# A change to a kernel

A Trainium2 kernel in raw Bass. Each change is traced through the code before it is run; then its result is given, and at the end why.

## The inputs

From the reference program:

~~~python
D_MODEL = 1024
BATCH = 1
SEQ = 1024
DEPTH = 1
N_MIXERS = 2
N_ATTN_LAYERS = (DEPTH + N_MIXERS - 1) // N_MIXERS
N_CONV_LAYERS = DEPTH // N_MIXERS
HEAD_DIM = 64
N_Q_HEADS = D_MODEL // HEAD_DIM
N_KV_HEADS = 4
GQA_GROUP = N_Q_HEADS // N_KV_HEADS
WINDOW = 128
Q_DIM = N_Q_HEADS * HEAD_DIM
KV_DIM = N_KV_HEADS * HEAD_DIM
QKV_DIM = Q_DIM + 2 * KV_DIM
NUM_BUCKETS = 32
MAX_EXACT = NUM_BUCKETS // 2
MAX_DISTANCE = 128
CONV_CHANNELS = D_MODEL
CONV_WIDTH = 31
N_EXPERTS = 32
TOP_K = 4
D_EXPERT = D_MODEL
SWIGLU_LIMIT = 7.0
SWIGLU_ALPHA = 1.702
EXPERT_BLOCK = 128
NORM_EPS = 1e-5
NEG_INF = -1e30
kernel_name = "hybrid_swa_conformer_moe_adaln"
_drawn_inputs = setup_inputs
def setup_inputs(seed: int = 0) -> dict:
    key = jax.random.key(seed)
    ks = jax.random.split(key, 32)
    D, E, F = D_MODEL, N_EXPERTS, D_EXPERT
    nrm = lambda k, shape, s: jax.random.normal(k, shape, jnp.float32) * s
    return {
        "x": nrm(ks[0], (BATCH, SEQ, D), 1.0),
        "c": nrm(ks[1], (BATCH, D), 1.0),
        "w_mod": nrm(ks[2], (DEPTH, D, 6 * D), 0.5 * D ** -0.5),
        "b_mod": nrm(ks[3], (DEPTH, 6 * D), 0.02),
        "norm_mix_g": 1.0 + nrm(ks[4], (DEPTH, D), 0.02),
        "norm_ffn_g": 1.0 + nrm(ks[5], (DEPTH, D), 0.02),
        "attn_w_qkv": nrm(ks[6], (N_ATTN_LAYERS, D, QKV_DIM), D ** -0.5),
        "attn_b_qkv": nrm(ks[7], (N_ATTN_LAYERS, QKV_DIM), 0.02),
        "attn_w_o": nrm(ks[8], (N_ATTN_LAYERS, Q_DIM, D), Q_DIM ** -0.5),
        "attn_b_o": nrm(ks[9], (N_ATTN_LAYERS, D), 0.02),
        "attn_sinks": nrm(ks[10], (N_ATTN_LAYERS, N_Q_HEADS), 0.5),
        "rel_bias_table": nrm(ks[11], (NUM_BUCKETS, N_Q_HEADS), 0.5),
        "conv_w_in": nrm(ks[12], (N_CONV_LAYERS, D, 2 * CONV_CHANNELS), D ** -0.5),
        "conv_b_in": nrm(ks[13], (N_CONV_LAYERS, 2 * CONV_CHANNELS), 0.02),
        "conv_w_dw": nrm(ks[14], (N_CONV_LAYERS, CONV_WIDTH, CONV_CHANNELS), CONV_WIDTH ** -0.5),
        "conv_b_dw": nrm(ks[15], (N_CONV_LAYERS, CONV_CHANNELS), 0.02),
        "conv_ln_g": 1.0 + nrm(ks[16], (N_CONV_LAYERS, CONV_CHANNELS), 0.02),
        "conv_ln_b": nrm(ks[17], (N_CONV_LAYERS, CONV_CHANNELS), 0.02),
        "conv_w_out": nrm(ks[18], (N_CONV_LAYERS, CONV_CHANNELS, D), CONV_CHANNELS ** -0.5),
        "conv_b_out": nrm(ks[19], (N_CONV_LAYERS, D), 0.02),
        "router_w": nrm(ks[20], (DEPTH, D, E), D ** -0.5),
        "router_b": nrm(ks[21], (DEPTH, E), 0.01),
        "moe_w_in": nrm(ks[22], (DEPTH, E, D, 2 * F), D ** -0.5),
        "moe_b_in": nrm(ks[23], (DEPTH, E, 2 * F), 0.02),
        "moe_w_out": nrm(ks[24], (DEPTH, E, F, D), F ** -0.5),
        "moe_b_out": nrm(ks[25], (DEPTH, E, D), 0.02),
        "final_norm_g": 1.0 + nrm(ks[26], (D,), 0.02),
    }
def setup_inputs(seed=0):
    import zlib
    import numpy as np
    out = dict(_drawn_inputs(seed))
    spreads = {}
    factors = {'norm_mix_g': 8.0,
     'norm_ffn_g': 3.404,
     'attn_b_qkv': 6.055,
     'attn_b_o': 5.728,
     'attn_sinks': 59.876,
     'router_b': 21.902,
     'moe_b_in': 8.0,
     'moe_b_out': 41.676,
     'final_norm_g': 7.717}
    for name, (base, spread) in spreads.items():
        noise = np.random.default_rng([zlib.crc32(name.encode()), seed]).standard_normal(out[name].shape)
        drawn = base * np.exp(spread * noise) if base else spread * noise
        out[name] = __import__('jax').numpy.asarray(drawn.astype(out[name].dtype))
    for name, factor in factors.items():
        out[name] = (out[name] * factor).astype(out[name].dtype)
    return out
~~~

## The kernel

This version passes the check below. Parts that the changes do not touch are left out, as marked.

~~~python
import numpy as np
import concourse.bass as bass
from concourse import mybir
from contextlib import ExitStack
P = 128
D = 1024
SEQ = 1024
KT = D // P
TT = SEQ // P
HD = 64
NQ, NKV, GRP = 16, 4, 4
QKV = 1536
# ... lines 13 to 19 left out
RROW = 3 * P
# ... lines 21 to 27 left out
PIECE = 4096
NPIECE = 6
# ... lines 30 to 32 left out
MCOLS = 512
NMOD = 6 * D // MCOLS
V_BMOD, V_GMIX, V_GFFN, V_BQKV, V_BO, V_N = 0, 48, 56, 64, 76, 84
# ... lines 36 to 41 left out
def program(nc, x, c, w_mod, vecs, w_qkv, w_o, sinks, rel_table, router_w, router_b,
# ... lines 43 to 50 left out
    with ctx:
        def sb(name, shape, dt=f32):
            return ctx.enter_context(nc.sbuf_tensor(name, shape, dt))
        def sem(name):
            return ctx.enter_context(nc.semaphore(name))
        bias_rows_d = nc.dram_tensor("bias_rows_d", [NQ, P, RROW], f32).ap()
# ... lines 57 to 61 left out
        ring = sb("ring", [P, NPIECE * PIECE])
        xr = sb("xr", [P, TT, D])
        U = sb("U", [P, 18432])
        def piece(p):
            return ring[:, p * PIECE:(p + 1) * PIECE]
        wq = ring[:, 0:2 * PIECE].rearrange("p (k n) -> p k n", k=KT)
        wkv = piece(2).rearrange("p (k n) -> p k n", k=KT)
        hT = ring[:, 3 * PIECE:5 * PIECE].rearrange("p (k n) -> p k n", k=KT)
        attnT = hT
        wo = wq
        late = 2 * PIECE
        scores = ring[:, late:late + 2048].rearrange("p (b h n) -> p b h n", b=2, h=GRP)
        heads = ring[:, late + 2048:late + 2560].rearrange("p (b n) -> p b n", b=2)
        gated = ring[:, late + 2560:late + 3072]
        junk2 = ring[:, late + 3072:late + 3584].bitcast(mybir.dt.bfloat16)
        mask = ring[:, late + 3584:late + 3648].rearrange("p (t e) -> p t e", t=2)
        ids_f = ring[:, late + 3648:late + 3840]
        macc = ring[:, late + 3840:late + 4096].rearrange("p (t e) -> p t e", t=TT)
        probsT = ring[:, 5 * PIECE:5 * PIECE + 2048].rearrange("p (b n) -> p b n", b=2)
        gmB = ring[:, 5 * PIECE + 2048:5 * PIECE + 3072]
        gboB = ring[:, 5 * PIECE + 3072:6 * PIECE]
# ... lines 83 to 85 left out
        stages = [U[:, 0:PIECE], U[:, PIECE:2 * PIECE], piece(5), piece(3)]
        stage_of = [0, 1, 2, 3, 0, 1, 2, 0, 1, 2, 0, 1]
        mod_sum = U[:, 15872:16896].rearrange("p (b n) -> p b n", b=2)
        qT = U[:, 0:8192].rearrange("p (h m n) -> p h m n", h=2, m=KT)
        kT = U[:, 8192:12288].rearrange("p (g n) -> p g n", g=NKV)
# ... lines 91 to 101 stand in the diff
        xT = U[:, 6144:8192].rearrange("p (k n) -> p k n", k=KT)
        actT = U[:, 0:2048].rearrange("p (k n) -> p k n", k=KT)
        yT = U[:, 2048:4096].rearrange("p (k n) -> p k n", k=KT)
        ysb = U[:, 8192:10240].rearrange("p (b n) -> p b n", b=2)
# ... lines 106 to 130 left out
        col = [U[0:E, 18208 + n:18209 + n] for n in range(16)]
        keycol, rankcol, wcol, bcol, ovcol, nbcol, ostcol, endcol, incol, thrcol, ovrcol, tabcol, slotcol = col[0:13]
# ... lines 133 to 142 left out
        yg = ring[:, 0:NYG * TOPK * D].rearrange("p (b j n) -> p b j n", b=NYG, j=TOPK)
        outb = ring[:, 16384:18432].rearrange("p (b n) -> p b n", b=2)
        junk3 = ring[:, 18432:19456]
        ident = sb("ident", [P, P])
        ones = sb("ones", [P, P])
# ... lines 148 to 152 left out
        modT = sb("modT", [P, 48])
        cT = sb("cT", [P, KT])
        cS = sb("cS", [P, KT])
        cA = sb("cA", [P, KT])
        Am = sb("Am", [P, KT])
# ... lines 158 to 160 left out
        table = sb("table", [NBUCKET, NQ])
        sinkB = sb("sinkB", [P, NQ])
        nsink = sb("nsink", [P, NQ])
        ss = sb("ss", [P, 3 * TT + 2])
# ... lines 165 to 167 left out
        rstd = sb("rstd", [P, 3 * TT + 2])
# ... lines 169 to 199 left out
        def bank(b, n=1):
            return ps[:, 512 * b:512 * (b + n)]
        s_c = sem("c_loaded"); s_vec = sem("vecs_loaded")
        s_x = [sem(f"x_loaded{t}") for t in range(TT)]
        s_small = sem("bias_inputs_loaded"); s_bv = sem("v_bias_and_sinks_loaded"); s_router = sem("router_loaded")
        s_mod = [sem(f"mod_piece_loaded{b}") for b in range(4)]
        s_msum = sem("mod_summed"); s_modmm = sem("mod_product"); s_modT = sem("modT_ready")
        s_wkv = sem("wkv_loaded"); s_wq = sem("wq_loaded"); s_const = sem("constants_ready"); s_p = sem("pool_chain")
        s_v = sem("dve_chain"); s_a = sem("act_chain")
# ... lines 209 to 215 stand in the diff
        s_qkv = sem("qkv_product"); s_qa = sem("qkv_by_act"); s_qv = sem("qkv_by_dve"); s_kd = sem("k_doubled")
        s_wo = [sem(f"wo_loaded{z}") for z in range(2)]
        s_sc = sem("scores_product"); s_sadd = sem("scores_biased"); s_nm = sem("negmax_ready")
# ... lines 219 to 221 left out
        s_rec = sem("denominators_ready"); s_gt = sem("gated_ready"); s_dg = sem("diag_ready"); s_bc = sem("broadcast_product"); s_gB = sem("gates_broadcast"); s_xb = sem("x_plus_bias")
# ... lines 223 to 243 left out
        s_og = sem("overflow_rows_gathered"); s_ox = sem("overflow_rows_transposed"); s_oxT = sem("overflow_xT_ready")
        s_omm = sem("overflow_product"); s_ogr = sem("overflow_glu_ready"); s_osg = sem("overflow_sigmoid_ready")
        s_oact = sem("overflow_act_ready"); s_ome = sem("overflow_down_evacuated"); s_oyt = sem("overflow_y_transposed")
# ... lines 247 to 257 stand in the diff
            else:
                eng.wait_ge(s_qa, by_act.index(n) + 1)
        def o_start(t):
# ... lines 261 to 286 left out
        def _(sp):
# ... lines 288 to 290 left out
            def load_mod(n):
                earlier = [m for m in range(n) if stage_of[m] == stage_of[n]]
                if earlier:
                    sp.wait_ge(s_msum, earlier[-1] + 1)
                sp.dma_start(stages[stage_of[n]].rearrange("p (t n) -> p t n", t=KT), mod_v[n])\
# ... lines 296 to 325 stand in the diff
            for h in range(NQ):
                g, r = h // GRP, h % GRP
                place = g * GRP + (r % 2) * 2 + r // 2
                src = bass.AP(tensor=bias_rows_d.tensor, offset=h * P * RROW + P - 1, ap=[[RROW - 1, P], [1, 2 * P]])
                sp.dma_start(relT[:, place, :], src).then_inc(s_T, 16)
            wo_v = w_o.rearrange("(k p) n -> p k n", p=P)
            for z in range(2):
                sp.wait_ge(s_qkv, len(groups) + (z + 1) * KT)
# ... lines 334 to 337 left out
            def store_x1(t):
                sp.wait_ge(s_x1, 2 * t + 2)
                sp.dma_start(acc_d[t * P:(t + 1) * P, :], xr[:, t, :]).then_inc(s_x1d, 16)
            sp.wait_ge(s_x1, 2)
            for b in range(2):
                sp.dma_start(acc_d[SEQ + b * P:SEQ + (b + 1) * P, :], xr[:, 0, :]).then_inc(s_x1d, 16)
# ... lines 344 to 356 left out
            for r in range(E):
                e = sp.value_load(experts[:, r:r + 1], min_val=0, max_val=E - 1)
                for p in range(NPIECE):
                    if r:
                        sp.wait_ge(s_mm, (r - 1) * 16 + steps_to[p])
                    elif p == 1:
# ... lines 363 to 365 left out
            for t in range(TT):
                sp.dma_start(xr[:, t, :], acc_d[t * P:(t + 1) * P, :]).then_inc(s_x[t], 16)
            for t in range(TT):
                sp.wait_ge(s_ob, t + 1)
                sp.dma_start(out[t * P:(t + 1) * P, :], xr[:, t, :]).then_inc(s_st[t % 2], 16)
# ... lines 371 to 375 left out
            with sp.If(n_more >= 1):
# ... lines 377 to 384 left out
                for t in range(TT):
                    sp.dma_start(xr[:, t, :], acc_d[t * P:(t + 1) * P, :]).then_inc(s_x[t], 16)
# ... lines 387 to 392 left out
        def _(pool):
            pc = [0]
            def link(ins):
                pc[0] += 1
                ins.then_inc(s_p, 1)
# ... lines 398 to 403 stand in the diff
                               base=0, pattern=[[-1, P]], channel_multiplier=1)
            pool.affine_select(out=tri[:, :], in_=ones[:, :], compare_op=ALU.is_gt, fill=0.0,
                               base=0, pattern=[[1, P]], channel_multiplier=-1)
# ... lines 407 to 409 left out
            def rstd_of(first, n):
                link(pool.tensor_scalar(var[:, first:first + n], ss[:, first:first + n], 1.0 / D, EPS, ALU.mult, ALU.add))
                return pool.tensor_tensor(out=rstd[:, first:first + n], in0=var[:, first:first + n],
                                          in1=mhalf[:, 0:n], op=ALU.pow)
# ... lines 414 to 419 stand in the diff
            for n in range(TT):
                pool.wait_ge(s_sq2, n + 1)
                rstd_of(TT + n, 1).then_inc(s_rstd2, 1)
# ... lines 423 to 469 left out
            link(pool.tensor_scalar(var[0:n, at:at + 1], ss[0:n, at:at + 1], ss[0:n, at + 1:at + 2], EPS, ALU.add, ALU.add))
            pool.tensor_tensor(out=rstd[0:n, at:at + 1], in0=var[0:n, at:at + 1], in1=mhalf[0:n, 0:1], op=ALU.pow)\
# ... lines 472 to 524 left out
        def _(act):
# ... lines 526 to 530 left out
            act.dma_start(table[:, :], rel_table).then_inc(s_small, 16)
            act.dma_start(bucketR, bucket_rows).then_inc(s_small, 16)
            act.dma_start(fillR, window_fill).then_inc(s_small, 16)
            act.wait_ge(s_c, 16)
# ... lines 535 to 559 stand in the diff
                if kind == "k":
                    for z in range(2):
                        part = slice(64 * z, 64 * z + 64)
                        last = act.activation(kT[part, 2 * m + z, h * 512:h * 512 + 512], bank(n % 4)[part, :], ACT.Identity,
                                              bias=vecT[part, V_BQKV + 8 + m:V_BQKV + 9 + m])
                else:
                    if m == 0:
# ... lines 567 to 572 stand in the diff
                act.wait_ge(s_ptr, u + 1)
                if u >= 2:
                    act.wait_ge(s_pv, u - 1)
                src = bank(4).rearrange("p (h k n) -> p h k n", h=2, k=2)
                dst = probsT[:, u % 2, 0:512].rearrange("p (h k n) -> p h k n", h=2, k=2)
                lo_k = 0 if u // NKV else 1
                act.activation(dst[:, :, lo_k:, :], src[:, :, lo_k:, :], ACT.Copy).then_inc(s_pta, 1)
            def heads_evacuate(u):
                b, g = u // NKV, u % NKV
                act.wait_ge(s_ot, u + 1)
                act.activation(attnT[:, 2 * g:2 * g + 2, b * P:(b + 1) * P],
                               bank(6)[:, 0:256].rearrange("p (m n) -> p m n", m=2), ACT.Copy).then_inc(s_at, 1)
            def exps(u):
                z = 0 if u // NKV else P
                act.wait_ge(s_nm, u + 1)
                for r in range(GRP):
                    act.activation(scores[:, u % 2, r, z:], scores[:, u % 2, r, z:], ACT.Exp,
                                   bias=negm[:, u % 2, r:r + 1], accum_out=rs[:, u % 2, r:r + 1])
                act.activation(es[:, u % 2, :], dsk[:, u % 2, :], ACT.Exp).then_inc(s_exp, 1)
            def squares2(t):
# ... lines 593 to 595 left out
                act.activation(junk2, xr[:, t, :], ACT.Square, accum_out=ss[:, TT + t:TT + t + 1]).then_inc(s_sq2, 1)
            def h2_evacuate(t, h):
# ... lines 598 to 600 left out
                for k in range(4 * h, 4 * h + 4):
                    last = act.activation(h2T[:, t % 2, k, :], bank(2)[:, (k % 4) * P:(k % 4 + 1) * P], ACT.Identity,
                                          scale=Af[:, k:k + 1], bias=modT[:, 24 + k:25 + k])
                last.then_inc(s_h2a, 1)
            exps(0)
            for u in range(STEPS):
# ... lines 607 to 612 left out
                if u - 1 in q_late:
                    m, z = q_late[u - 1]
                    act.wait_ge(s_qkv, len(groups) + u)
                    act.activation(qT[:, 1, m, z * 256:z * 256 + 256], bank(7)[:, 0:256], ACT.Identity, scale=0.125,
                                   bias=bq8[:, m:m + 1])\
# ... lines 618 to 624 left out
            def rows_evacuate(r, q):
# ... lines 626 to 628 left out
                for k in range(q * each, (q + 1) * each):
                    at = k % each * (512 // each)
                    last = act.activation(xT[:, k, 0:n], bank(4 + q % 2)[:, at:at + n], ACT.Identity,
                                          scale=Af[:, k:k + 1], bias=modT[:, 24 + k:25 + k])
                last.then_inc(s_xT, 1)
            def final_squares(t):
                act.wait_ge(s_x[t], 32)
                if t:
                    act.wait_ge(s_sq3, t)
                act.activation(junk5, xr[:, t, :], ACT.Square, accum_out=ss[:, 16 + t:17 + t]).then_inc(s_sq3, 1)
            def slot(r):
                n = WIDTHS[r]
                for j in range(8):
                    act.wait_ge(s_gr, r * 8 + j + 1)
                    act.activation(sbuf_[:, j % 2, 0:n], gbuf[:, j % 2, 0:n], ACT.Sigmoid, scale=1.702)\
# ... lines 644 to 649 left out
                for m in range(8):
# ... lines 651 to 653 left out
                    act.activation(yT[:, m, 0:n], bank(m % 4)[:, 0:n], ACT.Identity, scale=modT[:, 40 + m:41 + m],
                                   bias=biasT[:, 16 + m, r:r + 1]).then_inc(s_me, 1)
# ... lines 656 to 665 left out
            for h in range(2):
                half = slice(h * 512, h * 512 + 512)
                act.wait_ge(s_ye, y_done[E - 1] + h + 1)
                act.activation(junk5[0:n, half], ysb[0:n, 0, half], ACT.Square, scale=D ** -0.5,
                               accum_out=ss[0:n, 3 * TT + h:3 * TT + h + 1]).then_inc(s_lsq, 1)
            act.wait_ge(s_over, 1)
            n_more = act.value_load(n_over, min_val=0, max_val=NOVER)
            with act.If(n_more >= 1):
                with act.Fori(0, NOVER) as i:
                    with act.If(i < n_more):
                        act.wait_ge(s_ox, i * 1 + 1)
                        for k in range(KT):
                            last = act.activation(xT[:, k, 0:P], bank(4 + k // 4)[:, k % 4 * P:(k % 4 + 1) * P], ACT.Identity,
                                                  scale=Af[:, k:k + 1], bias=modT[:, 24 + k:25 + k])
                        last.then_inc(s_oxT, 1)
                        for j in range(8):
                            act.wait_ge(s_ogr, i * 8 + j + 1)
                            act.activation(sbuf_[:, j % 2, 0:P], gbuf[:, j % 2, 0:P], ACT.Sigmoid, scale=1.702).then_inc(s_osg, 1)
                        for m in range(8):
                            act.wait_ge(s_omm, i * 16 + 8 + m + 1)
                            act.activation(yT[:, m, 0:P], bank(m % 4)[:, 0:P], ACT.Identity, scale=modT[:, 40 + m:41 + m],
                                           bias=bias_now[:, 16 + m:17 + m]).then_inc(s_ome, 1)
                for t in range(TT):
# ... lines 689 to 691 left out
                    act.activation(junk3, xr[:, t, :], ACT.Square, accum_out=ss[:, 16 + t:17 + t]).then_inc(s_sq3, 1)
        @block.vector
        def _(dve):
# ... lines 695 to 697 left out
                ins.then_inc(s_v, 1)
                dve.wait_ge(s_v, vc[0])
            dve.wait_ge(s_cs, 1)
# ... lines 701 to 706 stand in the diff
                dve.tensor_scalar(p_e[quarter, :], p_f[quarter, :], float(j * E), None, ALU.subtract)
            link(dve.tensor_copy(e_f[:, :], e_i))
            link(dve.tensor_copy(token_f[:, :], tok_i[:, :]))
            dve.tensor_scalar(token_f[:, :], token_f[:, :], 1.0, None, ALU.add)
# ... lines 711 to 716 stand in the diff
                                  in1=vecT[:, 4 * n:4 * n + 4], op=ALU.add).then_inc(s_modT, 1)
                dve.wait_ge(s_modT, n + 1)
            def mod_sum_of(n):
                b = stage_of[n]
                dve.wait_ge(s_mod[b], 16 * (stage_of[:n].count(b) + 1))
                if n >= 2:
                    dve.wait_ge(s_modmm, n - 1)
                w = stages[b].rearrange("p (t n) -> p t n", t=KT)
                link(dve.tensor_scalar(mod_sum[:, n % 2, :], w[:, 0, :], cA[:, 0:1], None, ALU.mult))
                for t in range(1, KT):
                    ins = dve.scalar_tensor_tensor(out=mod_sum[:, n % 2, :], in0=w[:, t, :], scalar=cA[:, t:t + 1],
                                                   in1=mod_sum[:, n % 2, :], op0=ALU.mult, op1=ALU.add)
                    if t < KT - 1:
# ... lines 730 to 754 stand in the diff
            for n, (kind, t, _) in enumerate(groups):
                if kind == "v":
# ... lines 757 to 762 stand in the diff
                        mod_sum_of(piece_n + 2)
# ... lines 764 to 775 stand in the diff
            dve.wait_ge(s_T, NQ * 16)
            def scores_in(u):
                b, g = u // NKV, u % NKV
# ... lines 779 to 784 left out
                dve.tensor_tensor(out=s, in0=src, in1=relT[:, g * GRP:(g + 1) * GRP, z:], op=ALU.add).then_inc(s_sadd, 1)
# ... lines 786 to 791 left out
            def probs_out(u):
# ... lines 793 to 799 left out
                link(dve.tensor_tensor(out=den[:, u % 2, :], in0=rs[:, u % 2, :], in1=es[:, u % 2, :], op=ALU.add))
                dve.reciprocal(rec[:, u % 2, :], den[:, u % 2, :]).then_inc(s_rec, 1)
            def heads_out(u):
# ... lines 803 to 808 left out
                by = rec[:, u % 2, :].rearrange("p (a r o) -> p a r o", a=2, o=1).to_broadcast([P, 2, 2, HD])
                dve.tensor_tensor(out=dst, in0=src, in1=by, op=ALU.mult).then_inc(s_o, 1)
            def residual(t, h):
# ... lines 812 to 816 left out
                dve.tensor_tensor(out=xr[:, t, cols], in0=xr[:, t, cols], in1=gated, op=ALU.add).then_inc(s_x1, 1)
            def norm2(t):
# ... lines 819 to 822 left out
                dve.tensor_scalar(xn2[:, t % 2, :], xr[:, t, :], rstd[:, TT + t:TT + t + 1], None, ALU.mult)\
                    .then_inc(s_xn2, 1)
            def choose(t):
# ... lines 826 to 828 left out
                link(dve.tensor_tensor(out=lg[:, :], in0=bank(3)[:, 0:E], in1=brB[:, :], op=ALU.add))
# ... lines 830 to 833 left out
                link(dve.tensor_tensor(out=onehot,
                                       in0=here.rearrange("p (j o) -> p j o", o=1).to_broadcast([P, TOPK, E]),
                                       in1=e_f[:, :].rearrange("p (o e) -> p o e", o=1).to_broadcast([P, TOPK, E]),
                                       op=ALU.is_equal))
                dve.tensor_reduce(out=mask[:, t % 2, :], in_=onehot.rearrange("p j e -> p e j"), axis=AX.X,
                                  op=ALU.add).then_inc(s_mask, 1)
                dve.wait_ge(s_mask, t + 1)
                if t:
                    dve.tensor_tensor(out=macc[:, t, :], in0=macc[:, t - 1, :], in1=mask[:, t % 2, :], op=ALU.add).then_inc(s_macc, 1)
# ... lines 843 to 848 left out
            def places(t):
                here = destf[:, t * TOPK:(t + 1) * TOPK]
                dve.wait_ge(s_rank, t + 1)
                link(dve.tensor_tensor(out=ohp[:, :, :], in0=onehot,
                                       in1=bank(3)[:, 0:E].rearrange("p (o e) -> p o e", o=1).to_broadcast([P, TOPK, E]),
                                       op=ALU.mult))
                link(dve.tensor_reduce(out=here, in_=ohp[:, :, :], axis=AX.X, op=ALU.add))
# ... lines 856 to 858 left out
            def add_list(t):
                dve.wait_ge(s_list, t + 1)
                src = bank(3)[:, 288:288 + IDS]
                if t:
                    ins = dve.tensor_tensor(out=ids_f, in0=src, in1=ids_f, op=ALU.add)
# ... lines 864 to 889 left out
            link(dve.scalar_tensor_tensor(out=junk4, in0=keyrow, scalar=keycol4, in1=ones[:, 0:E], op0=ALU.is_gt, op1=ALU.mult,
                                          accum_out=rankcol4))
# ... lines 892 to 900 left out
            for b, rows in ((0, P), (1, IDS - P)):
                link(dve.tensor_scalar(spare[:, b:b + 1], p_f[:, :], float(SEQ + 1 + b * P), None, ALU.add))
                link(dve.tensor_scalar(no_row[0:rows, b, :], bank(6)[0:rows, 32 * b:32 * b + 32], 0.0, spare[0:rows, b:b + 1],
                                       ALU.is_equal, ALU.mult))
                dve.scalar_tensor_tensor(out=sum_rows[0:rows, b, :], in0=no_row[0:rows, b, :], scalar=-1.0,
                                         in1=bank(6)[0:rows, 32 * b:32 * b + 32], op0=ALU.add, op1=ALU.add)
            link(dve.scalar_tensor_tensor(out=junk, in0=perm, scalar=1.0, in1=row_w[0:E, :], op0=ALU.mult, op1=ALU.mult,
                                          accum_out=wcol))
            dve.scalar_tensor_tensor(out=junk, in0=perm, scalar=1.0, in1=row_iota[0:E, 0:E], op0=ALU.mult, op1=ALU.mult,
                                     accum_out=slotcol)
            link(dve.scalar_tensor_tensor(out=destf[:, :], in0=eidx, scalar=float(SEQ), in1=destf[:, :], op0=ALU.mult, op1=ALU.add))
            link(dve.tensor_scalar(ovcol, cnt_col, wcol, 0.0, ALU.subtract, ALU.max))
            link(dve.tensor_scalar(nbcol, ovcol, 0.0, None, ALU.is_gt))
            for over in range(P, SEQ, P):
                ins = dve.scalar_tensor_tensor(out=nbcol, in0=ovcol, scalar=float(over), in1=nbcol, op0=ALU.is_gt, op1=ALU.add)
# ... lines 916 to 928 left out
            dve.tensor_scalar(dg[:, 2, :], ident[0:E, 0:E], ovrcol, None, ALU.mult).then_inc(s_dgs, 1)
# ... lines 930 to 954 left out
            def rows_gate(r):
                dve.wait_ge(s_gg, gathers[r + 1] * 16)
                for b, rows in blocks(r):
                    last = dve.scalar_tensor_tensor(out=junk_e[0:rows, b, :], in0=e_f[0:rows, :], scalar=rows3[0:rows, 0, r:r + 1],
                                                    in1=slot_gates[0:rows, b, :], op0=ALU.is_equal, op1=ALU.mult,
                                                    accum_out=gate[0:rows, b:b + 1])
                last.then_inc(s_gate, 1)
                dve.wait_ge(s_gate, r + 1)
            def rows_out(r, rounds):
                dve.wait_ge(s_sg_in, gathers[r + 1] * 16)
                for q, (b, h) in enumerate(y_rounds(r)):
# ... lines 966 to 970 left out
                    dve.scalar_tensor_tensor(out=half, in0=bank((4 if b else 6) + h)[0:rows, :], scalar=gate[0:rows, b:b + 1],
                                             in1=half, op0=ALU.mult, op1=ALU.add).then_inc(s_ye, 1)
            def slot(r):
                n = WIDTHS[r]
                def up(j):
                    dve.wait_ge(s_mm, r * 16 + j + 1)
                    dve.tensor_scalar(gbuf[:, j % 2, 0:n], bank(j % 4)[:, 0:n], biasT[:, j, r:r + 1], 7.0,
                                      ALU.add, ALU.min).then_inc(s_gr, 1)
                    dve.tensor_scalar(lbuf[j % 3][:, 0:n], bank(j % 4)[:, 256:256 + n], biasT[:, 8 + j, r:r + 1], -6.0,
                                      ALU.add, ALU.max).then_inc(s_je, 1)
# ... lines 981 to 994 left out
            def output_places():
                dve.tensor_copy(dest, destf[:, :])
                link(dve.tensor_tensor(out=oh_all[:, :, :],
                                       in0=eidx.rearrange("p (t o) -> p t o", o=1).to_broadcast([P, TT * TOPK, E]),
                                       in1=e_f[:, :].rearrange("p (o e) -> p o e", o=1).to_broadcast([P, TT * TOPK, E]),
# ... lines 1000 to 1002 left out
                link(dve.tensor_tensor(out=oh_val[:, :, :], in0=oh_all[:, :, :],
                                       in1=flat.rearrange("p (n o) -> p n o", o=1).to_broadcast([P, TT * TOPK, E]), op=ALU.mult))
                link(dve.tensor_reduce(out=all_gates, in_=oh_val.rearrange("p (t j) e -> p t e j", j=TOPK), axis=AX.X, op=ALU.add))
                dve.engine_nop().then_inc(s_yd, 1)
                for v in range(1, 3):
                    link(dve.tensor_tensor(out=oh_val[:, :, :], in0=oh_all[:, :, :],
                                           in1=rows3[:, v, :].rearrange("p (o e) -> p o e", o=1).to_broadcast([P, TT * TOPK, E]),
                                           op=ALU.mult))
                    link(dve.tensor_reduce(out=ysum[:, v, :], in_=oh_val[:, :, :], axis=AX.X, op=ALU.add))
                link(dve.tensor_tensor(out=inside, in0=destf[:, :], in1=ysum[:, 1, :], op=ALU.is_ge))
                dve.tensor_tensor(out=flat_o, in0=flat, in1=inside, op=ALU.mult)
                link(dve.tensor_tensor(out=ydf, in0=destf[:, :], in1=ysum[:, 2, :], op=ALU.add))
# ... lines 1015 to 1021 left out
            for t in range(TT):
                dve.wait_ge(s_rstd3, t + 1)
                dve.scalar_tensor_tensor(out=xr[:, t, :], in0=xr[:, t, :], scalar=rstd[:, 16 + t:17 + t],
# ... lines 1025 to 1030 left out
            dve.scalar_tensor_tensor(out=xg[0:n, 0, :], in0=ysb[0:n, 0, :], scalar=rstd[0:n, 3 * TT:3 * TT + 1], in1=fgB[0:n, :],
                                     op0=ALU.mult, op1=ALU.mult).then_inc(s_lob, 1)
            s_done = s_dg
# ... lines 1034 to 1038 left out
            def finish(t):
# ... lines 1040 to 1042 left out
                dve.scalar_tensor_tensor(out=outb[:, t % 2, :], in0=xr[:, t, :], scalar=rstd[:, 16 + t:17 + t],
# ... lines 1044 to 1046 left out
            with dve.If(n_more >= 1):
                with dve.Fori(0, NOVER) as i:
                    with dve.If(i < n_more):
# ... lines 1050 to 1052 left out
                        for j in range(8):
                            dve.wait_ge(s_omm, i * 16 + j + 1)
                            dve.tensor_scalar(gbuf[:, j % 2, 0:P], bank(j % 4)[:, 0:P], bias_now[:, j:j + 1], 7.0,
                                              ALU.add, ALU.min).then_inc(s_ogr, 1)
                            dve.tensor_scalar(lbuf[j % 3][:, 0:P], bank(j % 4)[:, 256:256 + P], bias_now[:, 8 + j:9 + j], -6.0,
                                              ALU.add, ALU.max)
# ... lines 1059 to 1067 left out
                for t in range(TT + 1):
                    if t < TT:
                        dve.wait_ge(s_x[t], 48)
                        dve.wait_ge(s_yg[t % NYG], 64 * (t // NYG + 1))
                        for j in range(TOPK):
                            ins = dve.scalar_tensor_tensor(out=xr[:, t, :], in0=yg[:, t % NYG, j, :],
                                                           scalar=gates_o[:, t, j:j + 1], in1=xr[:, t, :],
                                                           op0=ALU.mult, op1=ALU.add)
# ... lines 1076 to 1082 left out
        def _(pe):
            pe.wait_ge(s_const, 1)
            pe.wait_ge(s_vec, 16)
            pe.transpose(bank(6)[:, 0:V_N], vecr[:, :], ident[0:V_N, 0:V_N]).then_inc(s_vT, 1)
            def mod_products(n):
                if n == 0:
                    pe.wait_ge(s_vecT, 1)
                elif n >= 2:
                    pe.wait_ge(s_modT, n - 1)
                pe.wait_ge(s_msum, n + 1)
                for q in range(4):
# ... lines 1094 to 1121 stand in the diff
                                         start=(k == 0), stop=(k == KT - 1))
                    else:
                        w = wq if kind == "q" else wkv
# ... lines 1125 to 1137 stand in the diff
                    pe.wait_ge(s_sadd, u)
                for place in range(GRP):
                    r = head_at(place)
                    part = slice(64 * (r % 2), 64 * (r % 2) + 64)
# ... lines 1142 to 1146 left out
            def probs_transpose(u):
# ... lines 1148 to 1151 left out
                for place in range(GRP):
                    for kb in range(0 if u // NKV else 1, 2):
                        last = pe.transpose(bank(4, 2)[:, (place * 2 + kb) * P:(place * 2 + kb + 1) * P],
                                            scores[:, u % 2, place, kb * P:(kb + 1) * P], ident[:, :])
# ... lines 1156 to 1170 left out
            def heads_transpose(u):
                pe.wait_ge(s_o, u + 1)
                for z in range(2):
                    last = pe.transpose(bank(6)[:, z * P:(z + 1) * P], heads[:, u % 2, z * P:(z + 1) * P], ident[:, :])
                last.then_inc(s_ot, 1)
            pe.wait_ge(s_qa, len(by_act))
            pe.wait_ge(s_qv, len(by_dve))
# ... lines 1178 to 1193 left out
            def q_product(m, z):
                pe.wait_ge(s_qa, len(by_act) + 2 * m + z)
                for k in range(KT):
                    last = pe.matmul(bank(7)[:, 0:256], wq[:, k, m * P:(m + 1) * P], hT[:, k, 512 + z * 256:768 + z * 256],
                                     start=(k == 0), stop=(k == KT - 1))
                last.then_inc(s_qkv, 1)
            def xn2_transpose(t, h):
# ... lines 1201 to 1203 left out
                for k in range(4):
                    last = pe.transpose(bank(2)[:, k * P:(k + 1) * P],
                                        xn2[:, t % 2, (4 * h + k) * P:(4 * h + k + 1) * P], ident[:, :])
# ... lines 1207 to 1218 left out
            def ranks(t):
                pe.wait_ge(s_mask, t + 1)
                last = pe.matmul(bank(3)[:, 0:E], tri[:, :], mask[:, t % 2, :], start=True, stop=(t == 0))
                if t:
                    last = pe.matmul(bank(3)[:, 0:E], ones[:, :], macc[:, t - 1, :], start=False, stop=True)
# ... lines 1224 to 1252 left out
            pe.matmul(bank(2)[:, 256:256 + E], ones[:, :], macc[:, TT - 1, :], start=True, stop=True)
            for j in range(TOPK):
                last = pe.matmul(bank(2)[j * E:(j + 1) * E, 288:289], macc[:, TT - 1, :], ones[:, 0:1], start=True, stop=True)
# ... lines 1256 to 1264 left out
            pe.matmul(bank(3)[0:1, 161:162], nbcol, ones[0:E, 0:1], start=True, stop=True).then_inc(s_ost, 1)
            pe.wait_ge(s_dgs, 1)
            pe.matmul(bank(3)[:, 192:288], ones[0:E, :], dg.rearrange("p v e -> p (v e)"), start=True, stop=True).then_inc(s_rows, 1)
            pe.wait_ge(s_tab, 1)
            pe.matmul(bank(2)[0:1, 0:64], slotcol, member, start=True, stop=True)
            pe.matmul(bank(2)[0:1, 64:128], ones[0:E, 0:1], places_o, start=True, stop=True).then_inc(s_tabp, 1)
# ... lines 1271 to 1439 left out
~~~

## The check

Each version is built for the chip and then run in the instruction-level simulator with its race detector on. The run must end, and the outputs must be finite and agree with the reference within bounds. A version can fail by a data race, a semaphore race, a deadlock, NaN or inf, wrong values, a read of memory that it has not written, or a refusal by the build. The simulator fills memory that was never written with NaN and refuses most reads of bytes that still belong to an earlier tile.

## Change 1, to the kernel above

~~~diff
--- before.py
+++ after.py
@@ -91,11 +91,12 @@
         vv = U[:, 12288:14336].rearrange("p (t n) -> p t n", t=TT)
         relT = U[:, 14336:18432].rearrange("p (h n) -> p h n", h=NQ)
         junk1 = U[:, 8192:9216]
-        xn1 = ring[:, 0:2 * PIECE].rearrange("p (b n) -> p b n", b=TT)
+        cpad = U[:, 16896:17152].rearrange("p (t n) -> p t n", t=KT)
+        scale_x = U[:, 17408:18432].rearrange("p (t n) -> p t n", t=TT)
         rowsR = U[0:NQ, 14336:14720]
         bucketR = U[0:NBUCKET, 14720:15104]
         fillR = U[0:NQ, 15104:15488]
-        diag = ring[:, late + 2560:late + 2816].rearrange("p (b n) -> p b n", b=2)
+        diag = ring[:, late:late + 2048].rearrange("p (b n) -> p b n", b=2 * KT)
         xn2 = U[:, 0:2048].rearrange("p (b n) -> p b n", b=2)
         h2T = U[:, 2048:4096].rearrange("p (b k n) -> p b k n", b=2, k=KT)
         xg = U[:, 4096:6144].rearrange("p (b n) -> p b n", b=2)
@@ -209,7 +210,7 @@
         s_pl = sem("place_row_ready"); s_cs = sem("sigmoid_c"); s_ca = sem("silu_c")
         s_vT = sem("vecs_transposed"); s_vecT = sem("vecT_ready")
         s_sq = sem("squares_done"); s_rstd = sem("rstd_ready")
-        s_xn = sem("xn_ready"); s_xt = sem("x_transposed"); s_hta = sem("hT_by_act"); s_htv = sem("hT_by_dve")
+        s_xn = sem("x_scales_ready"); s_mpp = sem("mod_partial_product"); s_xt = sem("x_transposed"); s_hta = sem("hT_by_act"); s_htv = sem("hT_by_dve")
         s_coef = sem("norm_coefs")
         s_R = sem("bias_row_product"); s_Rs = sem("bias_rows_ready"); s_Rd = sem("bias_rows_stored")
         s_T = sem("bias_tables_loaded")
@@ -247,11 +248,16 @@
         s_go = sem("overflow_dma_goes"); s_oye = sem("overflow_y_evacuated"); s_oyst = sem("overflow_y_stored"); s_ov = sem("overflow_dve_chain")
         s_yd = sem("y_places_ready"); s_yg = [sem(f"y_gathered{b}") for b in range(NYG)]
         s_acc = sem("rows_added"); s_sq3 = sem("squares3_done"); s_rstd3 = sem("rstd3_ready"); s_ob = sem("out_ready"); s_st = [sem(f"out_stored{b}") for b in range(2)]
-        groups = [("k", m, h) for m in range(2) for h in range(2)] + [("v", t, 0) for t in range(TT)] \
-            + [("q", m, 0) for m in range(KT)]
+        groups = [(kind, m, h) for h in range(2)
+                  for kind, m in [("k", 0), ("k", 1)] + [("v", 4 * h + t) for t in range(4)]] + [("q", m, 0) for m in range(KT)]
+        tile_after = {0: 4, 1: 5, 2: 6, 3: 7}
+        NPART = 4
+        def x_bank(t, h):
+            return (2 * t + h) % 4 if t < 4 else 4 + h
         by_act = [n for n, g in enumerate(groups) if g[0] != "v"]
         by_dve = [n for n, g in enumerate(groups) if g[0] == "v"]
-        mod_after = {1: (4,), 2: (5,), 3: (6,), 5: (7,), 7: (8,), 10: (9,), 12: (10,), 13: (11,)}
+        mod_after = {5: (4,), 6: (5,), 7: (6,), 9: (7,), 11: (8,), 12: (9,), 13: (10,), 14: (11,)}
+        gates_after = {15: range(KT), 16: range(KT, 2 * KT)}
         def wait_group_evacuated(eng, n):
             if groups[n][0] == "v":
                 eng.wait_ge(s_qv, by_dve.index(n) + 1)
@@ -296,30 +302,25 @@
                     .then_inc(s_mod[stage_of[n]], 16)
             def load_x(t):
                 sp.dma_start(xr[:, t, :], x[t * P:(t + 1) * P, :]).then_inc(s_x[t], 16)
-            load_mod(0)
-            load_x(0)
-            load_mod(1)
-            load_x(1)
-            load_mod(2)
-            load_mod(3)
-            for t in range(2, TT):
+            for n in range(4):
+                load_mod(n)
+            for t in range(4):
                 load_x(t)
             wq_v = w_qkv.rearrange("(k p) n -> p k n", p=P)
             sp.dma_start(wkv, wq_v[:, :, D:QKV]).then_inc(s_wkv, 16)
-            for n in range(4, 9):
-                load_mod(n)
-            sp.wait_ge(s_xt, 2 * TT)
+            for t in range(4, TT):
+                load_x(t)
             for z in range(2):
                 sp.dma_start(wq[:, :, z * 512:z * 512 + 512], wq_v[:, :, z * 512:z * 512 + 512]).then_inc(s_wq, 16)
-            for n in range(9, NMOD):
+            for n in range(4, NMOD):
                 load_mod(n)
-            sp.wait_ge(s_Rs, 1)
-            sp.dma_start(bias_rows_d, rowsR.rearrange("h (o n) -> h o n", o=1).to_broadcast([NQ, P, RROW])).then_inc(s_Rd, 16)
             sp.wait_ge(s_qa, 4)
             for g in range(NKV):
                 here = slice(64 * (g % 2), 64 * (g % 2) + 64)
                 there = slice(64 - 64 * (g % 2), 128 - 64 * (g % 2))
                 sp.dma_start(kT[there, g, :], kT[here, g, :]).then_inc(s_kd, 16)
+            sp.wait_ge(s_Rs, 1)
+            sp.dma_start(bias_rows_d, rowsR.rearrange("h (o n) -> h o n", o=1).to_broadcast([NQ, P, RROW])).then_inc(s_Rd, 16)
             sp.wait_ge(s_Rd, 16)
             sp.wait_ge(s_modmm, NMOD)
             sp.wait_ge(s_pl, 1)
@@ -398,6 +399,7 @@
                 pool.wait_ge(s_p, pc[0])
             pool.memset(mhalf[:, :], -0.5)
             pool.memset(ones[:, :], 1.0)
+            pool.memset(cpad, 0.0)
             link(pool.memset(ident[:, :], 0.0))
             pool.iota(places_i, pattern=[[1, IDS]], base=0, channel_multiplier=0)
             pool.affine_select(out=ident[:, :], in_=ident[:, :], compare_op=ALU.not_equal, fill=1.0,
@@ -414,6 +416,8 @@
             for t in range(TT):
                 pool.wait_ge(s_sq, t + 1)
                 rstd_of(t, 1).then_inc(s_rstd, 1)
+                pool.wait_ge(s_rstd, t + 1)
+                pool.tensor_scalar(scale_x[:, t, :], ident[:, :], rstd[:, t:t + 1], None, ALU.mult).then_inc(s_xn, 1)
             pool.wait_ge(s_gB, 1)
             for t in range(TT):
                 pool.tensor_tensor(out=xr[:, t, :], in0=xr[:, t, :], in1=gboB, op=ALU.add).then_inc(s_xb, 1)
@@ -535,25 +539,30 @@
             act.activation(cS[:, :], cT[:, :], ACT.Sigmoid).then_inc(s_cs, 1)
             act.wait_ge(s_vT, 1)
             act.activation(vecT[:, :], bank(6)[:, 0:V_N], ACT.Copy).then_inc(s_vecT, 1)
-            for t in range(TT + 1):
-                if t < TT:
-                    act.wait_ge(s_x[t], 16)
-                    if t:
-                        act.wait_ge(s_sq, t)
-                    act.activation(junk1, xr[:, t, :], ACT.Square, accum_out=ss[:, t:t + 1]).then_inc(s_sq, 1)
-                if t >= 1:
-                    act.wait_ge(s_rstd, t)
-                    act.activation(xn1[:, t - 1, :], xr[:, t - 1, :], ACT.Copy, scale=rstd[:, t - 1:t]).then_inc(s_xn, 1)
+            def squares(t):
+                act.wait_ge(s_x[t], 16)
+                if t:
+                    act.wait_ge(s_sq, t)
+                act.activation(junk1, xr[:, t, :], ACT.Square, accum_out=ss[:, t:t + 1]).then_inc(s_sq, 1)
+            def tile_evacuate(t):
+                act.wait_ge(s_xt, 2 * t + 1)
+                for k in range(4):
+                    last = act.activation(hT[:, k, t * P:(t + 1) * P], bank(x_bank(t, 0))[:, k * P:(k + 1) * P],
+                                          ACT.Identity, scale=Am[:, k:k + 1], bias=modT[:, k:k + 1])
+                last.then_inc(s_hta, 1)
+            squares(0)
+            squares(1)
+            squares(2)
+            act.wait_ge(s_coef, 1)
+            tile_evacuate(0)
+            squares(3)
+            for t in range(1, 4):
+                tile_evacuate(t)
             act.dma_start(bvB[:, :], vecs.rearrange("r n -> (r n)")[(V_BQKV + 10) * P:(V_BQKV + 12) * P]
                            .partition_broadcast(P)).then_inc(s_bv, 16)
             act.dma_start(sinkB[:, :], sinks.partition_broadcast(P)).then_inc(s_bv, 16)
-            act.wait_ge(s_coef, 1)
-            for t in range(TT):
-                act.wait_ge(s_xt, 2 * t + 1)
-                for k in range(4):
-                    last = act.activation(hT[:, k, t * P:(t + 1) * P], bank(2 * t % 4)[:, k * P:(k + 1) * P],
-                                          ACT.Identity, scale=Am[:, k:k + 1], bias=modT[:, k:k + 1])
-                last.then_inc(s_hta, 1)
+            for t in range(4, TT):
+                squares(t)
             for n in by_act:
                 kind, m, h = groups[n]
                 act.wait_ge(s_qkv, n + 1)
@@ -567,6 +576,11 @@
                         act.wait_ge(s_msum, NMOD)
                     last = act.activation(qT[:, 0, m, :], bank(n % 4), ACT.Identity, scale=0.125, bias=bq8[:, m:m + 1])
                 last.then_inc(s_qa, 1)
+                if n == 0:
+                    tile_evacuate(4)
+                elif n == 1:
+                    for t in range(5, TT):
+                        tile_evacuate(t)
             act.dma_start(brB[:, :], router_b.partition_broadcast(P)).then_inc(s_router, 16)
             act.dma_start(wr[:, :, :], router_w.rearrange("(k p) n -> p k n", p=P)).then_inc(s_router, 16)
             def probs_evacuate(u):
@@ -701,6 +715,7 @@
             dve.tensor_tensor(out=cA[:, :], in0=cT[:, :], in1=cS[:, :], op=ALU.mult).then_inc(s_ca, 1)
             dve.wait_ge(s_ca, 1)
             dve.wait_ge(s_const, 1)
+            dve.tensor_copy(cpad[:, :, 0:1], cA[:, :].rearrange("p (t o) -> p t o", o=1)).then_inc(s_ca, 1)
             link(dve.tensor_copy(p_f[:, :], p_i[:, :]))
             for j in range(TOPK):
                 quarter = slice(j * E, (j + 1) * E)
@@ -711,6 +726,9 @@
             dve.tensor_copy(place_row[:, :], places_i).then_inc(s_pl, 1)
             dve.wait_ge(s_vecT, 1)
             dve.tensor_scalar(bq8[:, :], vecT[:, V_BQKV:V_BQKV + 8], 0.125, None, ALU.mult)
+            dve.wait_ge(s_small, 48)
+            dve.wait_ge(s_R, 1)
+            dve.tensor_tensor(out=rowsR, in0=bank(5)[0:NQ, 0:RROW], in1=fillR, op=ALU.add).then_inc(s_Rs, 1)
             def mod_evacuate(n):
                 dve.wait_ge(s_modmm, n + 1)
                 dve.tensor_tensor(out=modT[:, 4 * n:4 * n + 4], in0=bank(6 + n % 2)[:, 4 * n:4 * n + 4],
@@ -730,25 +748,23 @@
                         link(ins)
                     else:
                         ins.then_inc(s_msum, 1)
-            for n in range(4):
-                mod_sum_of(n)
-                if n:
-                    mod_evacuate(n - 1)
-            mod_evacuate(3)
+            for n in range(NPART):
+                dve.wait_ge(s_mpp, n + 1)
+                if n >= 2:
+                    dve.wait_ge(s_modmm, n - 1)
+                dve.tensor_copy(mod_sum[:, n % 2, :], bank(4)).then_inc(s_msum, 1)
+                mod_evacuate(n)
             link(dve.scalar_tensor_tensor(out=Am[:, :], in0=modT[:, 8:16], scalar=1.0,
                                           in1=vecT[:, V_GMIX:V_GMIX + 8], op0=ALU.add, op1=ALU.mult))
             dve.engine_nop().then_inc(s_coef, 1)
-            for t in range(TT):
+            def tile_out(t):
                 dve.wait_ge(s_xt, 2 * t + 2)
                 for k in range(4, 8):
-                    last = dve.tensor_scalar(hT[:, k, t * P:(t + 1) * P], bank((2 * t + 1) % 4)[:, (k - 4) * P:(k - 3) * P],
+                    last = dve.tensor_scalar(hT[:, k, t * P:(t + 1) * P], bank(x_bank(t, 1))[:, (k - 4) * P:(k - 3) * P],
                                              Am[:, k:k + 1], modT[:, k:k + 1], ALU.mult, ALU.add)
                 last.then_inc(s_htv, 1)
-            dve.wait_ge(s_small, 48)
-            dve.wait_ge(s_R, 1)
-            dve.tensor_tensor(out=rowsR, in0=bank(5)[0:NQ, 0:RROW], in1=fillR, op=ALU.add).then_inc(s_Rs, 1)
-            mod_sum_of(4)
-            mod_sum_of(5)
+            for t in range(4):
+                tile_out(t)
             dve.wait_ge(s_bv, 32)
             dve.tensor_scalar(nsink[:, :].rearrange("p (g a r) -> p g a r", g=NKV, a=2),
                               sinkB[:, :].rearrange("p (g r a) -> p g a r", g=NKV, a=2), -1.0, None, ALU.mult)
@@ -757,6 +773,11 @@
                     dve.wait_ge(s_qkv, n + 1)
                     dve.tensor_tensor(out=vv[:, t, :], in0=bank(n % 4)[:, 0:256], in1=bvB[:, :], op=ALU.add)\
                         .then_inc(s_qv, 1)
+                if n in tile_after:
+                    tile_out(tile_after[n])
+                if n == 3:
+                    mod_sum_of(4)
+                    mod_sum_of(5)
                 for piece_n in mod_after.get(n, ()):
                     mod_evacuate(piece_n)
                     if piece_n + 2 < NMOD:
@@ -764,12 +785,11 @@
             dve.scalar_tensor_tensor(out=Af[:, :], in0=modT[:, 32:40], scalar=1.0,
                                      in1=vecT[:, V_GFFN:V_GFFN + 8], op0=ALU.add, op1=ALU.mult)
             link(dve.tensor_tensor(out=gbo[:, :], in0=modT[:, 16:24], in1=vecT[:, V_BO:V_BO + 8], op=ALU.mult))
+            dve.wait_ge(s_qkv, by_dve[-1] + 1)
             for n in range(2 * KT):
                 k = n % KT
                 col = modT[:, 16 + k:17 + k] if n < KT else gbo[:, k:k + 1]
-                if n >= 2:
-                    dve.wait_ge(s_bc, n - 1)
-                dve.tensor_scalar(diag[:, n % 2, :], ident[:, :], col, None, ALU.mult).then_inc(s_dg, 1)
+                dve.tensor_scalar(diag[:, n, :], ident[:, :], col, None, ALU.mult).then_inc(s_dg, 1)
             dve.wait_ge(s_bc, 2 * KT)
             dve.tensor_copy(gmB, bank(4, 2))
             dve.tensor_copy(gboB, bank(6, 2)).then_inc(s_gB, 1)
@@ -1094,28 +1114,53 @@
                     last = pe.matmul(bank(6 + n % 2)[:, 4 * n + q:4 * n + q + 1],
                                      mod_sum[:, n % 2, q * P:(q + 1) * P], ones[:, 0:1], start=True, stop=True)
                 last.then_inc(s_modmm, 1)
-            for n in range(4):
-                mod_products(n)
+            def mod_partials(n):
+                pe.wait_ge(s_mod[stage_of[n]], 16)
+                if n:
+                    pe.wait_ge(s_msum, n)
+                else:
+                    pe.wait_ge(s_ca, 2)
+                w = stages[stage_of[n]].rearrange("p (t n) -> p t n", t=KT)
+                for a in range(2):
+                    for g in range(4):
+                        t = 2 * g + a
+                        last = pe.matmul(bank(4)[32 * g:32 * g + 32, :], cpad[:, t, :], w[:, t, :], start=(a == 0), stop=(a == 1))
+                last.then_inc(s_mpp, 1)
+            def x_transpose(t):
+                pe.wait_ge(s_xn, t + 1)
+                if t == 4:
+                    pe.wait_ge(s_msum, NPART)
+                    pe.wait_ge(s_Rs, 1)
+                elif t > 4:
+                    pe.wait_ge(s_hta, t)
+                    pe.wait_ge(s_htv, t)
+                elif t >= 2:
+                    pe.wait_ge(s_hta, t - 1)
+                    pe.wait_ge(s_htv, t - 1)
+                for h in range(2):
+                    for k in range(4):
+                        last = pe.matmul(bank(x_bank(t, h))[:, k * P:(k + 1) * P],
+                                         xr[:, t, (4 * h + k) * P:(4 * h + k + 1) * P], scale_x[:, t, :], start=True, stop=True)
+                    last.then_inc(s_xt, 1)
             pe.wait_ge(s_small, 48)
             pe.matmul(bank(5)[0:NQ, 0:RROW], table[:, :], bucketR, start=True, stop=True).then_inc(s_R, 1)
-            for t in range(TT):
-                pe.wait_ge(s_xn, t + 1)
-                for h in range(2):
-                    n = 2 * t + h
-                    if n >= 4:
-                        pe.wait_ge(s_htv if h else s_hta, (n - 4) // 2 + 1)
-                    for k in range(4):
-                        last = pe.transpose(bank(n % 4)[:, k * P:(k + 1) * P],
-                                            xn1[:, t, (4 * h + k) * P:(4 * h + k + 1) * P], ident[:, :])
-                    last.then_inc(s_xt, 1)
+            for n in range(NPART):
+                mod_partials(n)
+                mod_products(n)
+            for t in range(4):
+                x_transpose(t)
             pe.wait_ge(s_wkv, 16)
-            pe.wait_ge(s_hta, TT)
-            pe.wait_ge(s_htv, TT)
             for n, (kind, m, h) in enumerate(groups):
                 if n >= 4:
                     wait_group_evacuated(pe, n - 4)
                 if n == by_dve[-1] + 1:
                     pe.wait_ge(s_wq, 32)
+                if kind == "v":
+                    pe.wait_ge(s_hta, m + 1)
+                    pe.wait_ge(s_htv, m + 1)
+                else:
+                    pe.wait_ge(s_hta, 4 * h + 4)
+                    pe.wait_ge(s_htv, 4 * h + 4)
                 for k in range(KT):
                     if kind == "v":
                         last = pe.matmul(bank(n % 4)[:, 0:256], hT[:, k, m * P:(m + 1) * P], wkv[:, k, 256:512],
@@ -1125,13 +1170,15 @@
                         last = pe.matmul(bank(n % 4), w[:, k, m * P:(m + 1) * P], hT[:, k, h * 512:h * 512 + 512],
                                          start=(k == 0), stop=(k == KT - 1))
                 last.then_inc(s_qkv, 1)
+                if n in tile_after:
+                    x_transpose(tile_after[n])
                 for piece_n in mod_after.get(n, ()):
                     mod_products(piece_n)
-            pe.wait_ge(s_modT, NMOD)
-            for n in range(2 * KT):
-                pe.wait_ge(s_dg, n + 1)
-                pe.matmul(bank(4, 4)[:, n * P:(n + 1) * P], ones[:, :], diag[:, n % 2, :], start=True, stop=True)\
-                    .then_inc(s_bc, 1)
+                for b in gates_after.get(n, ()):
+                    pe.wait_ge(s_modT, NMOD)
+                    pe.wait_ge(s_dg, b + 1)
+                    pe.matmul(bank(4, 4)[:, b * P:(b + 1) * P], ones[:, :], diag[:, b, :], start=True, stop=True)\
+                        .then_inc(s_bc, 1)
             def scores_product(u):
                 b, g = u // NKV, u % NKV
                 if u >= 1:
~~~

### Trace

1. The hunks, in diff order.
 - Layout: `xn1` is removed. `cpad` is U 16896:17152, `scale_x` is U 17408:18432, and `diag` grows to 16 blocks at ring 8192:10240.
 - Semaphores: `s_mpp` is added and `s_xn` now counts scales.
 - Tables: groups are reordered, `x_bank`, `tile_after` and `gates_after` are new, and `mod_after` is shifted.
 - SP: the loads are reordered, the `s_xt` wait before wq is dropped, and `s_kd` moves before `s_Rd`.
 - Pool: memset of `cpad`, and one `scale_x` write per tile.
 - ACT: `squares` and `tile_evacuate` are interleaved, and the `s_rstd` waits go.
 - DVE: the `cpad` column copy, an early `rowsR`, copies of bank 4, `tile_out`, and all diagonals written without a wait on `s_bc`.
 - PE: `mod_partials` in bank 4, `x_transpose` by matmul, and gate broadcasts inside the group loop.

2. Group order. Indices 0,1 are k at h=0; 2..5 are v0..v3; 6,7 are k at h=1; 8..11 are v4..v7; 12..19 are q. Hence `by_act` is 0,1,6,7,12..19 and `by_dve[-1]` is 11. `s_qa` at 4 means group 7 is evacuated, so all of K exists before the `s_kd` copies.

3. Is `cpad` fully written before PE reads it? Pool memsets it before the linked memset of `ident`, DVE waits `s_const`, then copies `cA` into column 0 and raises `s_ca` to 2. PE waits `s_ca` 2 at n=0. Region 16896:17152 starts where `mod_sum` (15872:16896) ends. Closed.

4. Is the partial product right? For t=2g+a the output is `bank(4)[32*g:32*g+32, :]`, 32 rows by 512 columns. Each quadrant opens with a=0 and adds a=1. The Trainium skill (PSUM) says groups in different quadrants of one bank are independent. Row 32g holds two t terms and the other rows are zero; `mod_products` sums all 128 rows against `ones`, giving all eight terms. Partial n waits `s_msum` n, so DVE has left bank 4 first. The values hold.

5. The mod pipeline. DVE at n=2 waits `s_modmm` 1 before rewriting `mod_sum` half 0, and n=3 waits 2. Load 4 waits `s_msum` 1, which DVE raises after `s_mpp` 1, so PE has read stage 0. `mod_sum_of(4)` waits `s_mod[0]` at 32. Load 11 waits `s_msum` 9, raised when DVE handles `mod_after[7]`. At n=12 ACT waits `s_msum` 12: `mod_after[12]` runs evacuate 9 then sum 11, and PE issues product 9 right after group 12. No cycle.

6. The x transposes. `lhsT` is tokens by 128 channels, `rhs` is diag(rstd), so the output is channels by tokens, scaled. Tiles 0..3 use banks 0,1,2,3,0,1,2,3; tile 2 waits `s_hta` 1 and `s_htv` 1, tile 3 waits 2. Tile 4 uses banks 4,5 after `s_msum` 4 and `s_Rs` 1; tile 5 waits 5, tile 7 waits 7. Group 0 waits both at 4, so banks 0..3 are free. Closed.

7. Can interleaving stall? After group 0 PE issues tile 4; ACT evacuates group 0, then tile 4; DVE runs `tile_out(4)` at n=0. PE's tile 5 waits 5 on each and gets it. ACT evacuates group 1, then tiles 5..7, which need PE after groups 1, 2, 3; groups 2 and 3 need no ACT group evacuation. Group 4 waits `s_qa` 1, group 6 waits `s_hta` 8. Tile 3 needs `squares(3)`, issued after `tile_evacuate(0)`, which needs only tile 0. No cycle.

8. Do wq, wkv and diagonals overlap live data? Wq goes to ring 0:8192, whose former user `xn1` is gone. The diagonals lie in wkv; DVE waits `s_qkv` 12, when all K and V matmuls are done. PE gates wait `s_modT` 12 and `s_dg` b+1; banks 4..7 have been evacuated by then. `scores` reuses the same bytes after DVE waited `s_bc` 16. Closed.

9. Does relT's load over `scale_x` and `cpad` wait for their readers? SP waits `s_modmm` 12, and product 11 follows every x transpose and partial on PE. Those waited on Pool and DVE writes. Closed.

10. What left with the removed ACT block? `act.wait_ge(s_rstd, t)` ran up to t=8. Pool raised `s_rstd` to 8 only after `s_sq` 8, so ACT formerly knew that square 7 had completed before writing kT. `junk1` is U 8192:9216 and kT starts at U 8192.

11. Is that ordering restored? ACT now runs `for t in range(4, TT): squares(t)` and directly afterwards group 0: `act.wait_ge(s_qkv, 1)`, then `kT[0:64, 0, 0:512]`, U 8192:8704. Square 7 writes all of 8192:9216 on 128 partitions. PE's group 0 waited `s_wkv`, `s_hta` 4 and `s_htv` 4; its transposes so far waited `s_xn` up to 4, hence `s_sq` 4 only. `squares(7)` waits `s_sq` 7, covering square 6. Nothing waits for `s_sq` 8 before the kT write.

12. Does one engine's queue suffice for that pair? The Trainium skill on ScalarE says back-to-back ACTIVATEs overlap by about 93 ns; strict FIFO is stated for the queue, not for write completion. Inside `squares`, `if t: act.wait_ge(s_sq, t)` has no purpose but ordering successive writes of `junk1` by ACT itself, and `final_squares` does the same for `junk5`. The kernel therefore treats same-engine write after write as needing a wait. This pair has none.

13. Other kT writes: z=1 at group 0 lands in columns 9216 up, outside `junk1`; group 6 writes 8704:9216 after PE waited `s_hta` 8, which implies tile 7's scale and so `s_sq` 8. Only the group 0 write is exposed.

14. Values and progress trace out well. The one open access is ACT's first kT write against `squares(7)` on `junk1`, exposed on every schedule in the wait graph. If the detector counted ACT's own order as enough for two writes, the version would be expected to pass; the forecast is a data race.

Verdict before the run: it fails with a data race (chance of passing: 34 in 100).

### Result

The version failed with a data race.

~~~text
RaceCondition: Single-core race (core 0)
WRITE(U) without proper synchronization with prior op WRITE(U) which is Activation instruction #31, but this WRITE is only synchronized with Activation instructions through #30.
Prior Instruction I-2848 : ACT Activation wait:S[squares_done]>=7 out=[dt.float32@U_set+8192:[[18432, 128], [1, 1024]], dt.float32@ss_set+7:[[26, 128], [1, 1]]] in=[dt.float32@xr_set+7168:[[8192, 128], [1, 1024]], 0, 1, 0] func=ActivationFunctionType.Square  update:S[squares_done]++1
Current Instruction I-2850 : ACT Activation wait:S[qkv_product]>=1 out=[dt.float32@U_set+8192:[[18432, 64], [1, 512]]] in=[dt.float32@ps_set:[[4096, 64], [1, 512]], dt.float32@vecT_set+72:[[84, 64], [1, 1]], 1, 0] func=ActivationFunctionType.Identity 
~~~

## Trying a fix

Steps 10 to 12 found it. In the message, I-2848 is `squares(7)`, waiting `squares_done` 7 and writing U from 8192 as `junk1`; I-2850 is group 0's `kT` write, waiting only `qkv_product` 1. Activation #31 needs a wait for `s_sq` 8.

~~~diff
--- before.py
+++ after.py
@@ -564,4 +564,5 @@
             for t in range(4, TT):
                 squares(t)
+            act.wait_ge(s_sq, TT)
             for n in by_act:
                 kind, m, h = groups[n]
~~~

The wait holds ACT until square 7 has completed, so every write of `junk1` precedes the first `kT` write. It adds no cycle: the squares need only the x loads, which SP issues without a wait, and each other. `s_sq` ends at exactly `TT`, so no later increment can race with the wait. The remaining risk is a second fault that the race hid, in the reordered groups, the reused banks or a left-out line. Chance of passing: 86 in 100.

The patched version passed the check.

One sentence of the try names the wrong instruction: Activation #31 is the prior one, `squares(7)`, and it is the current one, I-2850, that needs the wait for `s_sq` 8. That no other line raises `s_sq`, and that SP waits for nothing before the x loads, rests partly on left-out lines. The pass confirms that with `act.wait_ge(s_sq, TT)` no second race, deadlock or wrong value shows in this check; the patched version was not run on a chip. The wait is a real ordering and cures the fault. It gives up only the freedom of ACT to start group 0 while square 7 still runs, and keeps every line of the change. The printed lines show no other place to mend.

## Why change 1 failed

The message shows that queue order is not accepted for a write over bytes that ACT itself wrote: such a write needs a semaphore path from the earlier write's completion, or an explicit drain. Before the change `act.wait_ge(s_rstd, t)` reached t=8 and gave that path through Pool's wait on `s_sq`.

For a chip the case is unclear: whether overlapping writes of two ACTIVATEs can land out of order was not run.

The trace in hindsight. Steps 10, 11 and 12 decide the case, and they hold. The failing run settles the doubt left in step 14: the detector does not count ACT's own order for two writes. Rechecked: group 6 writes 8704:9216 behind `s_hta` 8, load 11 waits `s_msum` 9, and `by_dve[-1]` is 11. The patched version, one wait away, passes, which also bears out the closures of steps 3 to 9 under the simulator.

To carry over. When a change removes or reorders work that carried a wait, list which completions that wait proved, and check every scratch output whose bytes any engine, the writer itself included, later overwrites under another name, such as `junk1` under `kT`.
